# A change to a kernel

A Trainium2 kernel in raw Bass. Each change is traced through the code before it is run; then its result is given, and at the end why.

## The inputs

From the reference program:

~~~python
D_MODEL = 1024
BATCH = 1
SEQ = 256
DEPTH = 1
RET_HEADS = 8
RET_DK = 64
RET_DV = 128
DN_HEADS = 8
DN_DK = 128
DN_DV = 128
CHUNK = 128
SHORT_CONV = 4
FFN_CONV = 3
D_FF = 2816
ROPE_BASE = 10000.0
EPS = 1e-6
GN_EPS = 1e-5
RET_QK = RET_HEADS * RET_DK
RET_V = RET_HEADS * RET_DV
DN_QK = DN_HEADS * DN_DK
DN_V = DN_HEADS * DN_DV
SPLITS = (RET_QK, RET_QK, RET_V, RET_V, DN_QK, DN_QK, DN_V, DN_V, DN_HEADS, DN_HEADS, D_MODEL, D_MODEL)
D_IN = sum(SPLITS)
DN_CONV_CH = 2 * DN_QK + DN_V
DEPTH_2 = 2
N_META = 16
N_MIXERS = 2
EXPAND = 2
D_INNER = EXPAND * D_MODEL
RMS_EPS = 1e-6
N_RWKV_LAYERS = (DEPTH_2 + 1) // 2
N_MLA_LAYERS = DEPTH_2 // 2
RWKV_HEAD = 64
RWKV_HEADS = D_INNER // RWKV_HEAD
DECAY_LORA = 64
AAA_LORA = 64
RWKV_WIDTHS = (D_INNER, D_INNER, D_INNER, D_INNER, DECAY_LORA, AAA_LORA)
N_LERP = len(RWKV_WIDTHS)
RWKV_IN = sum(RWKV_WIDTHS)
GN_EPS_2 = 64e-5
MLA_HEADS = 16
QK_NOPE = 128
QK_ROPE = 64
V_HEAD = 128
Q_LORA = 512
KV_LORA = 256
Q_BLOCK = 128
def setup_inputs(seed=0):
    out = dict(first_inputs(seed))
    for name, value in second_inputs(seed + 1).items():
        if name != "x":
            out[name + "_2"] = value
    return out
def setup_inputs(seed=0):
    import zlib
    import numpy as np
    out = dict(_drawn_inputs(seed))
    spreads = {}
    factors = {'ffn_conv_b': 3.617,
     'rwkv_k_k_2': 3.21,
     'rwkv_ln_w_2': 2.977,
     'mla_q_norm_2': 5.043,
     'mla_kv_norm_2': 3.786,
     'rwkv_ln_b_2': 3.705}
    for name, (base, spread) in spreads.items():
        noise = np.random.default_rng([zlib.crc32(name.encode()), seed]).standard_normal(out[name].shape)
        drawn = base * np.exp(spread * noise) if base else spread * noise
        out[name] = __import__('jax').numpy.asarray(drawn.astype(out[name].dtype))
    for name, factor in factors.items():
        out[name] = (out[name] * factor).astype(out[name].dtype)
    return out
~~~

## The kernel

This version passes the check below. Parts that the changes do not touch are left out, as marked.

~~~python
from contextlib import ExitStack
import numpy as np
import concourse.bass as bass
from concourse import mybir
F32 = mybir.dt.float32
ALU = mybir.AluOpType
ACT = mybir.ActivationFunctionType
AX_X = mybir.AxisListType.X
P = 128
D = 1024
DT = D // P
T1 = 256
META = 16
T2 = T1 + META
H1 = 8
CH = 128
DFF = 2816
FT = DFF // P
# ... lines 19 to 26 stand in the diff
LEVELS = 7
EPS = 1e-6
GN_EPS = 1e-5
# ... lines 30 to 37 stand in the diff
RW_G, RW_WLO = 3 * INNER, 4 * INNER
MLA_CKV, MLA_ROPE, MLA_G = 512, 768, 832
# ... lines 40 to 90 left out
def constants():
# ... lines 92 to 103 left out
    for l in range(LEVELS):
        s = 1 << l
        lv[l] = ((i // s) % 2 == 1) & ((j // s) == (i // s) - 1)
    out["levels"] = lv.transpose(1, 0, 2).reshape(P, -1)
    sel = np.zeros((P, H1, P))
# ... lines 109 to 119 stand in the diff
    ang = (np.arange(T2, dtype=f)[None, :] * inv[lane % 32][:, None]).astype(f).astype(np.float64)
    sign = np.where(lane < 32, -1.0, 1.0)[:, None]
    out["cos"], out["sin"] = np.cos(ang), np.sin(ang) * sign
    neg = -3.0e38
    m = np.zeros((P, 384))
# ... lines 125 to 143 left out
def build(nc, xT, metaT, wstream, vecs, consts, decays, wdbda, wlora, outT):
    ctx = ExitStack()
    with ctx:
        def sb(name, shape):
            return ctx.enter_context(nc.sbuf_tensor(name, shape, F32))
        sems = {}
        def S(name):
            if name not in sems:
                sems[name] = ctx.enter_context(nc.semaphore(name))
            return sems[name]
        loaded = [S(f"weights_loaded{i}") for i in range(SLOTS)]
        ring = sb("ring", [P, SLOTS * CB * P])
        h = sb("h", [P, DT, T2])
        u = sb("u", [P, DT, T2])
        vec = sb("vec", [P, NVEC])
        con = sb("con", [P, NCONST])
# ... lines 160 to 170 stand in the diff
            elif len(dims) == 3:
                v = v.rearrange("p (a b c) -> p a b c", a=dims[0], b=dims[1])
            elif len(dims) == 4:
                v = v.rearrange("p (a b c d) -> p a b c d", a=dims[0], b=dims[1], c=dims[2])
            taken[0] = at + n
            return v
# ... lines 177 to 213 left out
        down = area(taken[0], 8, T1)
        xs = area(0, 4, DT, T2)
# ... lines 216 to 237 stand in the diff
        ckvn = area(taken[0], 2, T2)
        kr = area(taken[0], 2, T2)
# ... lines 240 to 248 left out
        bank = [ctx.enter_context(nc.psum_tensor(f"bank{i}", [P, 512], F32)) for i in range(8)]
        def C(name, n=P, rows_=P):
            return con[0:rows_, COFF[name]:COFF[name] + n]
        def V(name, t, rows_=P):
            return vec[0:rows_, VOFF[name] + t:VOFF[name] + t + 1]
        def eps_col(i):
# ... lines 255 to 260 stand in the diff
        block = ctx.enter_context(nc.Block())
        outputs = gemm_sizes()
        starts = np.cumsum([0] + outputs)
        assert starts[-1] == NBLOCKS, (starts[-1], NBLOCKS)
        last_reader = [int(np.searchsorted(starts, min((c + 1) * CB, NBLOCKS), side="left")) for c in range(NCHUNKS)]
# ... lines 266 to 268 left out
        def _(sp):
            sp.dma_start(h[:, :, META:], xT).then_inc(S("x_loaded"), 16)
            sp.dma_start(vec[:, :], vecs).then_inc(S("vec_loaded"), 16)
            sp.dma_start(con[:, :], consts).then_inc(S("con_loaded"), 16)
            for c in range(NCHUNKS):
                if c >= SLOTS:
                    sp.wait_ge(S("proj_done"), order_ids[last_reader[c - SLOTS] - 1])
                sp.dma_start(ring[:, (c % SLOTS) * CB * P:(c % SLOTS + 1) * CB * P], wstream[c])\
                  .then_inc(loaded[c % SLOTS], 16)
# ... lines 278 to 281 left out
            sp.dma_start(outT, h[:, :, META:]).then_inc(S("out_stored"), 16)
            sp.wait_ge(S("out_stored"), 16)
        @block.tensor
        def _(pe):
# ... lines 286 to 288 left out
            def weights(width=1):
                b = blk[0]
                c = b // CB
                if c > seen[0]:
                    seen[0] = c
                    pe.wait_ge(loaded[c % SLOTS], 16 * (c // SLOTS + 1))
                at = (b % (CB * SLOTS)) * P
                blk[0] += width
                return ring[:, at:at + width * P]
            def free_bank():
                if pn[0] >= 2:
                    pe.wait_ge(S("proj_taken"), pn[0] - 1)
# ... lines 301 to 381 left out
                ins = nc.tensor.matmul(bank[3][:, 8 * j:8 * j + 8], rows[0:8, r, c * CH:(c + 1) * CH], C("ident", 8, 8),
                                       start=True, stop=True)
            ins.then_inc(S("cols_done"), 1)
            pe.wait_ge(S("l2_done"), 8)
            for g in range(4):
# ... lines 387 to 401 left out
                        nc.tensor.matmul(bank[6][:, m * P:(m + 1) * P], conv[:, 16 + hd, t], C("ident"), start=True, stop=True)
                        ins = nc.tensor.matmul(bank[7][:, m * P:(m + 1) * P], conv[:, hd, t], C("ident"), start=True, stop=True)
# ... lines 404 to 407 left out
                    ins = nc.tensor.matmul(bank[3][:, m * P:(m + 1) * P], AMd[:, 0, m, :], C("ident"), start=True, stop=True)
# ... lines 409 to 446 left out
                nc.tensor.matmul(bank[6][:, :], C("mean128"), sq2, start=True, stop=True).then_inc(S("dn_var"), 1)
# ... lines 448 to 465 left out
            pe.wait_ge(S("lerped"), 1)
# ... lines 467 to 474 left out
            def lora(j, p):
                b = free_bank()
                r = slice(64 * j, 64 * j + 64)
# ... lines 478 to 573 stand in the diff
            norm(DT, T2)
            pe.wait_ge(S("u_ready"), 3)
# ... lines 576 to 580 left out
            pe.wait_ge(S("proj_taken"), pn[0])
            nc.tensor.matmul(bank[3][:, 0:T2], C("perm"), kr[:, 0, :], start=True, stop=True).then_inc(S("kr_swapped"), 1)
# ... lines 583 to 594 left out
            def swap_q(hd):
                pe.wait_ge(S("proj_taken"), raw_ready[hd])
# ... lines 597 to 601 left out
            for hd in range(AH):
# ... lines 603 to 605 left out
                pe.wait_ge(S("proj_taken"), in_ready[hd])
# ... lines 607 to 623 left out
                    ins = nc.tensor.matmul(o, src, C("ident", n, n), start=True, stop=True)
# ... lines 625 to 639 left out
        def _(act):
            taken_n = [0]
            chain = [0]
            def link(ins):
                chain[0] += 1
                ins.then_inc(S("act_chain"), 1)
                act.wait_ge(S("act_chain"), chain[0])
# ... lines 647 to 716 left out
            for g in range(4):
# ... lines 718 to 726 left out
                for i in range(2):
# ... lines 728 to 732 left out
                    ins = nc.scalar.activation(kbg[:, i, :], bank[7][:, (2 * i + 1) * P:(2 * i + 2) * P], ACT.Copy,
                                               scale=cols[:, 40 + hd:41 + hd])
# ... lines 735 to 740 left out
                nc.scalar.activation(vn0, bank[2][:, 256:512], ACT.Copy).then_inc(S("dn_wv_taken"), 1)
                act.wait_ge(S("dn_s"), g + 1)
                nc.scalar.activation(S1, bank[3][:, 0:256], ACT.Copy).then_inc(S("dn_s_taken"), 1)
                act.wait_ge(S("dn_v1"), g + 1)
                nc.scalar.activation(vn1, bank[4][:, 0:256], ACT.Copy).then_inc(S("dn_v1_taken"), 1)
                act.wait_ge(S("dn_o"), g + 1)
                nc.scalar.activation(sq2, bank[5][:, :], ACT.Square).then_inc(S("dn_o_sq"), 1)
                act.wait_ge(S("dn_var"), g + 1)
                nc.scalar.activation(rn2, bank[6][:, :], ACT.Sqrt, bias=eps_col(0)).then_inc(S("dn_sd"), 1)
# ... lines 750 to 777 left out
            act.wait_ge(S("proj_done"), order_ids[taken_n[0]])
            i = taken_n[0]
            taken_n[0] += 1
# ... lines 781 to 789 stand in the diff
                    take(g, ACT.Sigmoid, n=T2, bias=V("rwkv_a0_2", p))
                elif j == 5:
# ... lines 792 to 837 stand in the diff
            act.wait_ge(S("proj_taken"), taken_n[0])
# ... lines 839 to 846 left out
            act.wait_ge(S("proj_taken"), taken_n[0])
# ... lines 848 to 863 left out
            for hd in range(AH):
# ... lines 865 to 870 left out
                nc.scalar.activation(pr2[0:META, pb, :], pr2[0:META, pb, :], ACT.Exp, scale=SCALE_A, bias=nm[0:META, pb, 5:6],
                                     accum_out=nm[0:META, pb, 8:9]).then_inc(S("at_exp"), 1)
                act.wait_ge(S("at_pT"), hd + 1)
                nc.scalar.activation(pT[:, pb, 0:416], bank[6][:, 0:416], ACT.Copy)
                nc.scalar.activation(pT[0:META, pb, 416:432], bank[6][0:META, 416:432], ACT.Copy).then_inc(S("at_pT_taken"), 1)
# ... lines 876 to 880 left out
        def _(dve):
            chain = [0]
            V_ = nc.vector
            def link(ins):
                chain[0] += 1
                ins.then_inc(S("dve_chain"), 1)
                dve.wait_ge(S("dve_chain"), chain[0])
# ... lines 888 to 903 left out
            for s, first in enumerate((8, 0, 16)):
                dve.wait_ge(S("proj_taken"), 12 + 8 * (s + 1))
                for tap in (3, 0, 1, 2):
                    for b in range(8):
                        w = V("dn_conv_w", tap * 24 + first + b)
                        src, dst = raw[:, 8 * s + b, tap:tap + T1], conv[:, 8 * s + b, :]
# ... lines 910 to 1014 left out
            V_.tensor_tensor(h[:, :, META:], h[:, :, META:], conv[:, 0:8, :], ALU.add).then_inc(S("h_ready"), 1)
# ... lines 1016 to 1019 left out
            for m in range(FT + 1):
                if m < FT:
                    s = 2 * (m % 2)
                    dve.wait_ge(S("proj_taken"), 92 + 2 * m + 2)
# ... lines 1024 to 1026 left out
                    for tap in (2, 0, 1):
                        for j in range(2):
                            w = V("ffn_conv_w", tap * 44 + j * FT + m)
                            src, dst = up[:, s + j, tap:tap + T1], upc[:, s + j, :]
# ... lines 1031 to 1043 left out
            dve.wait_ge(S("proj_taken"), n0 + 8)
            V_.tensor_tensor(h[:, :, META:], h[:, :, META:], down, ALU.add).then_inc(S("h_ready"), 1)
# ... lines 1046 to 1048 left out
            norm([u[:, t, :] for t in range(DT)], [h[:, t, :] for t in range(DT)],
                 [V("norm_pre_2", t) for t in range(DT)], T2, None)
            V_.tensor_scalar(dx[:, :, 0:1], u[:, :, 0:1], -1.0, None, ALU.mult)
            link(V_.tensor_tensor(dx[:, :, 1:], u[:, :, 0:T2 - 1], u[:, :, 1:], ALU.subtract))
            for row, dst in ((4, xs_wa[:, 0]), (5, xs_wa[:, 1]), (1, xs[:, 0]), (0, xs[:, 1]), (2, xs[:, 2]), (3, xs[:, 3])):
                for t in range(DT):
# ... lines 1055 to 1125 stand in the diff
                     [V("norm_post_2", 8 * layer + t) for t in range(DT)], T2, None)
                V_.tensor_tensor(h[:, :, :], h[:, :, :], mo, ALU.add).then_inc(S(out_signal), 1)
# ... lines 1128 to 1139 left out
            V_.tensor_tensor(kr[:, 1, :], kr[:, 1, :], kr[:, 0, :], ALU.add).then_inc(S("kr_ready"), 1)
            def rotate_q(hd):
# ... lines 1142 to 1145 left out
                V_.tensor_tensor(q[:, 2, :], q[:, 1, :], q[:, 0, :], ALU.add).then_inc(S("qr_ready"), 1)
            rotate_q(0)
            for hd in range(AH):
# ... lines 1149 to 1155 left out
                V_.tensor_tensor(pr2[0:META, pb, :], bank[4][0:META, 0:T2], C("amask2", T2, META), ALU.add).then_inc(S("at_masked"), 1)
# ... lines 1157 to 1161 left out
                V_.tensor_scalar(nm[0:META, pb, 5:6], nm[0:META, pb, 2:3], -SCALE_A, None, ALU.mult).then_inc(S("at_max"), 1)
# ... lines 1163 to 1167 left out
                V_.tensor_scalar(pr2[0:META, pb, :], pr2[0:META, pb, :], nm[0:META, pb, 11:12], None, ALU.mult).then_inc(S("at_probs"), 1)
# ... lines 1169 to 1174 left out
        def _(pool):
            for g in range(4):
                pool.wait_ge(S("dn_A"), g + 1)
                for l in range(LEVELS):
                    if l >= 2:
                        pool.wait_ge(S("dn_y"), 6 * g + l - 2) if l >= 3 else pool.wait_ge(S("dn_step"), 7 * g + 1)
                    elif g >= 1:
# ... lines 1182 to 1193 stand in the diff
    n += [DT]
    for p in range(PAIRS):
# ... lines 1196 to 1202 left out
def kernel(**inputs):
# ... lines 1204 to 1208 left out
    for b, (w, r0, pieces) in enumerate(weight_order()):
        at = 0
# ... lines 1211 to 1240 left out
~~~

## The check

Each version is built for the chip and then run in the instruction-level simulator with its race detector on. The run must end, and the outputs must be finite and agree with the reference within bounds. A version can fail by a data race, a semaphore race, a deadlock, NaN or inf, wrong values, a read of memory that it has not written, or a refusal by the build. The simulator fills memory that was never written with NaN and refuses most reads of bytes that still belong to an earlier tile.

## Change 1, to the kernel above

~~~diff
--- before.py
+++ after.py
@@ -19,8 +19,7 @@
 RH = 32
 RN = 64
 PAIRS = RH // 2
-RC = 68
-NRC = T2 // RC
+RCH = [(0, META), (META, CH), (META + CH, CH)]
 INNER = 2048
 IT = INNER // P
 AH = 16
@@ -30,8 +29,9 @@
 GN_EPS_2 = 64e-5
 DECAY_C = float(np.exp(-0.5))
 SCALE_A = float(192 ** -0.5)
+ARENA = 29870
 CB = 16
-SLOTS = 8
+SLOTS = 7
 SPLITS = (512, 512, 1024, 1024, 1024, 1024, 1024, 1024, 8, 8, 1024, 1024)
 OFF = [int(v) for v in np.cumsum((0,) + SPLITS)]
 O_RQ, O_RK, O_RV, O_RG, O_DQ, O_DK, O_DV, O_DZ, O_DB, O_DA, O_GR, O_GD = OFF[:12]
@@ -109,11 +109,14 @@
     for h in range(H1):
         sel[h, h] = 1
     out["sel"] = sel.reshape(P, -1)
-    st, ca = (i > j)[:RC, :RC], (i >= j)[:RC, :RC]
-    m1, m2 = np.zeros((P, 2, RC)), np.zeros((P, 2, RC))
-    m1[:RC, 0], m1[:RC, 1], m2[:RC, 0], m2[:RC, 1] = st, -1.0 * ca, st, ca
-    out["mask_bk"] = np.concatenate([m1.reshape(P, -1), m2.reshape(P, -1)], axis=1)
-    out["reset"] = np.broadcast_to((np.arange(T2) % RC != 0) * 1.0, (P, T2))
+    for name, n in (("mask_rw", P), ("mask_rw0", META)):
+        m = np.zeros((P, 4, n))
+        m[:n, 0] = m[:n, 2] = (i > j)[:n, :n]
+        m[:n, 3] = (i >= j)[:n, :n]
+        m[:, 1] = -m[:, 3]
+        out[name] = m.reshape(P, -1)
+    starts = [t for t, _ in RCH]
+    out["reset"] = np.broadcast_to(~np.isin(np.arange(T2), starts) * 1.0, (P, T2))
     out["eps"] = np.broadcast_to(np.array([EPS, GN_EPS, GN_EPS_2]), (P, 3))
     inv = (f(10000.0) ** (-np.arange(0, 64, 2, dtype=f) / f(64))).astype(f)
     lane = np.arange(P) % 64
@@ -160,11 +163,11 @@
         sq = sb("sq", [P, DT, T2])
         sd = sb("sd", [P, T2])
         rs = sb("rs", [P, T2])
-        arena = sb("arena", [P, 27500])
+        arena = sb("arena", [P, ARENA])
         taken = [0]
         def area(at, *dims):
             n = int(np.prod(dims))
-            assert at + n <= 27500, (at, n)
+            assert at + n <= ARENA, (at, n)
             v = arena[:, at:at + n]
             if len(dims) == 2:
                 v = v.rearrange("p (a b) -> p a b", a=dims[0])
@@ -216,22 +219,33 @@
         dx = area(8704, DT, T2)
         xs_wa = area(8704 + 2176, 2, DT, T2)
         yo = area(8704, PAIRS, T2)
-        lo = area(8704 + 6528, T2)
+        cs, dd, Wc, kk2, sdk, kp = [area(13056 + i * T2, T2) for i in range(6)]
+        Wi, Wp, tk, kkn = cs, dd, kk2, sdk
+        lo = area(15232, T2)
+        gin = area(taken[0], 2, 6, T2)
         wl = area(taken[0], INNER)
-        gin = area(taken[0], 2, 6, T2)
-        f_off = taken[0]
-        cs, dd, Wc, Wi, Wp, kk2, sdk, kkn, kp, tk = [area(f_off + i * T2, T2) for i in range(10)]
-        ar = area(taken[0], 2, T2)
+        ar = area(taken[0], 2, 2, T2)
         bk = area(taken[0], 2, T2)
-        GG = area(taken[0], NRC, 2, 4 * RC)
-        AMr = area(f_off, 8, RC)
-        AMr2 = area(f_off + 5 * T2, 8, RC)
+        GG = area(taken[0], 2, 4, 4 * P)
+        G0 = area(taken[0], 2, 2, 4 * META)
+        tok = area(taken[0], 2, 3, 3, P)
+        bonv = area(taken[0], 2, T2)
+        sqr, sdn = rs[:, :], sd[:, :]
+        mids, fcol = area(taken[0], 2), area(taken[0], 2, 2)
         sqf = sq[:, :, :].rearrange("p a b -> p (a b)")
         uf = u[:, :, :].rearrange("p a b -> p (a b)")
-        Tr, Ur, Yr = [sqf[:, i * 8 * RC:(i + 1) * 8 * RC].rearrange("p (a b) -> p a b", a=8) for i in range(3)]
-        Zs, nSA, S0 = [sqf[:, 24 * RC + i * P:24 * RC + (i + 1) * P] for i in range(3)]
-        tok = uf[:, 0:NRC * 3 * P].rearrange("p (a b c) -> p a b c", a=NRC, b=3)
-        bon, ys = [uf[:, NRC * 3 * P + i * T2:NRC * 3 * P + (i + 1) * T2] for i in range(2)]
+        def four(flat, at):
+            return flat[:, at:at + 4 * P].rearrange("p (a b) -> p a b", a=4)
+        Ur = [four(uf, 0), four(uf, 512)]
+        Tr = four(uf, 1024)
+        Yr = [four(uf, 1536), four(sqf, 0)]
+        AMr = [four(sqf, 512), four(sqf, 1024)]
+        Zs, nSA = sqf[:, 1536:1664], sqf[:, 1664:1792]
+        S0 = uf[:, 2048:2176]
+        ys = sqf[:, 1792:1792 + T2]
+        T0, Y0, = [area(taken[0], 2, META) for _ in range(2)]
+        U0 = [area(taken[0], 2, META) for _ in range(2)]
+        AM0 = [area(taken[0], 2, META) for _ in range(2)]
         cq = area(0, 4, T2)
         ckv = area(taken[0], 2, T2)
         cqn = area(taken[0], 4, T2)
@@ -255,6 +269,10 @@
             return con[:, COFF["eps"] + i:COFF["eps"] + i + 1]
         levels = con[:, COFF["levels"]:COFF["levels"] + LEVELS * P].rearrange("p (l n) -> p l n", l=LEVELS)
         sel = con[:, COFF["sel"]:COFF["sel"] + H1 * P].rearrange("p (l n) -> p l n", l=H1)
+        def parts(ap, l, odd):
+            return ap.rearrange("p m (b e s) -> p m b e s", e=2, s=1 << l)[:, :, :, odd, :]
+        def packed(ap, l):
+            return ap.rearrange("p (m b s) -> p m b s", m=4, s=1 << l)
         def over(ap, n):
             r, c = ap.shape
             return ap.unsqueeze(1).to_broadcast([r, n, c])
@@ -478,96 +496,155 @@
                 nc.tensor.matmul(b[:, 0:T2], wl[r, p * P:(p + 1) * P], lo[r, :], start=True, stop=True)\
                     .then_inc(S("proj_done"), 1)
             def rwkv_project(p, j):
-                if j == 0 and p >= 1:
-                    pass
+                if p >= PAIRS:
+                    return
                 if j < 2:
                     lora(j, p)
                 else:
                     project(lambda k: xs[:, j - 2, k, :], DT, T2)
+            def grams(p, c):
+                t0, n = RCH[c]
+                t = slice(t0, t0 + n)
+                banks = ((5, 6), (2, 3), (4, 7))[c]
+                for i in range(2):
+                    for j in range(2):
+                        r = slice(64 * j, 64 * j + 64)
+                        ins = nc.tensor.matmul(bank[banks[j]][0:n, i * 2 * n:(i + 1) * 2 * n], bk[r, i, t], ar[r, p % 2, :, t],
+                                               start=True, stop=True)
+                ins.then_inc(S("rw_grams"), 1)
+            def to_tokens(p, c, b):
+                t0, n = RCH[c]
+                for j, src in enumerate((gin[:, p % 2, 4, :], bk[:, 1, :], bk[:, 0, :])):
+                    ins = nc.tensor.transpose(bank[b][0:n, j * P:(j + 1) * P], src[:, t0:t0 + n], C("ident"))
+                ins.then_inc(S("rw_toks"), 1)
+            def gram_of(p, c, j, i):
+                n = RCH[c][1]
+                g = G0[0:n, p % 2, j, :] if c == 0 else GG[:, p % 2, 2 * (c - 1) + j, :]
+                return g[:, i * n:(i + 1) * n]
+            def chain_z(p, c):
+                t0, n = RCH[c]
+                t = slice(t0, t0 + n)
+                if c >= 1:
+                    pe.wait_ge(S("rw_state_taken"), 2 * p + c)
+                    nc.tensor.matmul(bank[5][0:n, 0:P], ar[:, p % 2, 0, t], S0, start=True, stop=False)
+                for j in range(2):
+                    f = slice(64 * j, 64 * j + 64)
+                    ins = nc.tensor.matmul(bank[5][0:n, f], gram_of(p, c, j, 2), tok[0:n, p % 2, c, 0, f],
+                                           start=c == 0, stop=c == 0 or j == 1)
+                ins.then_inc(S("rw_z"), 1)
+                if c >= 1:
+                    nc.tensor.matmul(bank[7][:, t], S0, ar[:, p % 2, 1, t], start=True, stop=False).then_inc(S("rw_s0_read"), 1)
+            def chain_sa(p, c):
+                n = RCH[c][1]
+                pe.wait_ge(S("rw_z_taken"), 3 * p + c + 1)
+                for j in range(2):
+                    f = slice(64 * j, 64 * j + 64)
+                    inv = U0[p % 2][0:n, j, :] if c == 0 else Ur[p % 2][:, 2 * (c - 1) + j, :]
+                    ins = nc.tensor.matmul(bank[6][0:n, f], inv, Zs[0:n, f], start=True, stop=True)
+                ins.then_inc(S("rw_sa"), 1)
+            def chain_y(p, c):
+                t0, n = RCH[c]
+                t = slice(t0, t0 + n)
+                pe.wait_ge(S("rw_sa_taken"), 3 * p + c + 1)
+                if c < 2:
+                    nc.tensor.matmul(bank[5][:, 0:P], tok[0:n, p % 2, c, 1, :], tok[0:n, p % 2, c, 0, :], start=True, stop=False)
+                    nc.tensor.matmul(bank[5][:, 0:P], tok[0:n, p % 2, c, 2, :], nSA[0:n, :], start=False, stop=True)\
+                        .then_inc(S("rw_state"), 1)
+                for j in range(2):
+                    f = slice(64 * j, 64 * j + 64)
+                    nc.tensor.matmul(bank[7][f, t], nSA[0:n, f], gram_of(p, c, j, 1), start=c == 0, stop=False)
+                    ins = nc.tensor.matmul(bank[7][f, t], tok[0:n, p % 2, c, 0, f], gram_of(p, c, j, 3), start=False, stop=True)
+                ins.then_inc(S("rw_yc"), 1)
+            def center(p):
+                pe.wait_ge(S("rw_ys"), p + 1)
+                nc.tensor.matmul(bank[5][:, 0:T2], C("center64"), ys, start=True, stop=True).then_inc(S("rw_centered"), 1)
+            def variance(p):
+                pe.wait_ge(S("rw_sq"), p + 1)
+                nc.tensor.matmul(bank[6][:, 0:T2], C("mean64"), sqr, start=True, stop=True).then_inc(S("rw_var"), 1)
             pe.wait_ge(S("proj_taken"), pn[0])
             pe.wait_ge(S("wl_loaded"), 16)
-            for j in range(6):
+            for j in range(5):
                 rwkv_project(0, j)
             for p in range(PAIRS):
                 pe.wait_ge(S("rw_kk2"), p + 1)
                 nc.tensor.matmul(bank[2][:, 0:T2], C("ones64"), kk2, start=True, stop=True).then_inc(S("rw_kksum"), 1)
+                if p >= 2:
+                    variance(p - 2)
+                rwkv_project(p, 5)
+                for j in range(3):
+                    rwkv_project(p + 1, j)
                 pe.wait_ge(S("rw_feats"), p + 1)
-                nc.tensor.matmul(bank[2][:, 0:T2], C("ones64"), tk, start=True, stop=True).then_inc(S("rw_bonus"), 1)
-                vcur = gin[:, p % 2, 4, :]
-                for c in range(NRC):
-                    t = slice(c * RC, (c + 1) * RC)
-                    if c >= 1:
-                        pe.wait_ge(S("rw_grams_taken"), 4 * p + c)
-                    for i in range(2):
-                        for j in range(2):
-                            r = slice(64 * j, 64 * j + 64)
-                            ins = nc.tensor.matmul(bank[3 + j][0:RC, i * 2 * RC:(i + 1) * 2 * RC], bk[r, i, t], ar[r, :, t],
-                                                   start=True, stop=True)
-                    ins.then_inc(S("rw_grams"), 1)
-                    if c >= 1:
-                        pe.wait_ge(S("rw_toks_taken"), 4 * p + c)
-                    for j, src in enumerate((vcur, bk[:, 1, :], bk[:, 0, :])):
-                        ins = nc.tensor.matmul(bank[7][0:RC, j * P:(j + 1) * P], src[:, t], C("ident"), start=True, stop=True)
-                    ins.then_inc(S("rw_toks"), 1)
+                if p >= 2:
+                    pe.wait_ge(S("rw_pair_done"), p - 1)
+                nc.tensor.matmul(bank[3][:, 0:T2], C("ones64"), tk, start=True, stop=True).then_inc(S("rw_bonus"), 1)
+                grams(p, 0)
+                pe.wait_ge(S("rw_bonus_taken"), p + 1)
+                grams(p, 1)
+                grams(p, 2)
+                pe.wait_ge(S("rw_grams_taken"), 3 * p + 1)
+                to_tokens(p, 1, 5)
+                to_tokens(p, 2, 6)
+                pe.wait_ge(S("rw_toks_taken"), 3 * p + 1)
+                to_tokens(p, 0, 5)
+                am, T, U, Y = AMr, Tr, Ur[p % 2], Yr
                 pe.wait_ge(S("rw_mask"), 7 * p + 1)
-                pe.wait_ge(S("rw_grams_taken"), 4 * p + 4)
-                for m in range(8):
-                    ins = nc.tensor.matmul(bank[5 + m // 4][0:RC, (m % 4) * RC:(m % 4 + 1) * RC], AMr[0:RC, m, :],
-                                           C("ident", RC, RC), start=True, stop=True)
+                pe.wait_ge(S("rw_grams_taken"), 3 * p + 3)
+                for m in range(4):
+                    nc.tensor.transpose(bank[2][:, m * P:(m + 1) * P], am[0][:, m, :], C("ident"))
+                for j in range(2):
+                    ins = nc.tensor.transpose(bank[3][0:META, j * META:(j + 1) * META], AM0[0][0:META, j, :], C("ident", META, META))
                 ins.then_inc(S("rw_first"), 1)
                 for l in range(1, LEVELS):
+                    short = l < 4
                     pe.wait_ge(S("rw_mask"), 7 * p + l + 1)
                     pe.wait_ge(S("rw_step"), 7 * p + l)
-                    am = (AMr, AMr2)[l % 2]
-                    for m in range(8):
-                        ins = nc.tensor.matmul(bank[3 + m // 4][0:RC, (m % 4) * RC:(m % 4 + 1) * RC], am[0:RC, m, :],
-                                               Tr[0:RC, m, :], start=True, stop=True)
+                    for m in range(4):
+                        ins = nc.tensor.matmul(bank[2][:, m * 64:(m + 1) * 64], am[l % 2][:, m, :],
+                                               parts(T[:, m:m + 1, :], l, 0)[:, 0], start=True, stop=True)
+                    if short:
+                        for j in range(2):
+                            ins = nc.tensor.matmul(bank[2][0:META, 256 + j * META:256 + (j + 1) * META], AM0[l % 2][0:META, j, :],
+                                                   T0[0:META, j, :], start=True, stop=True)
                     ins.then_inc(S("rw_y"), 1)
-                    if p + 1 < PAIRS:
-                        rwkv_project(p + 1, l - 1)
+                    if l == 1:
+                        pe.wait_ge(S("rw_toks_taken"), 3 * p + 3)
+                    if p >= 1:
+                        (chain_z, chain_y)[(l - 1) % 2](p - 1, (l - 1) // 2)
                     pe.wait_ge(S("rw_y_taken"), 6 * p + l)
                     if l < LEVELS - 1:
-                        for m in range(8):
-                            nc.tensor.matmul(bank[5 + m // 4][0:RC, (m % 4) * RC:(m % 4 + 1) * RC], Ur[0:RC, m, :],
-                                             Yr[0:RC, m, :], start=True, stop=True)
-                    for m in range(8):
-                        ins = nc.tensor.matmul(bank[3 + m // 4][0:RC, (m % 4) * RC:(m % 4 + 1) * RC], Yr[0:RC, m, :],
-                                               Ur[0:RC, m, :], start=True, stop=True)
+                        for m in range(4):
+                            nc.tensor.matmul(bank[3][:, m * 64:(m + 1) * 64], U[:, m, :],
+                                             parts(Y[l % 2][:, m:m + 1, :], l, 0)[:, 0], start=True, stop=True)
+                        if short:
+                            for j in range(2):
+                                nc.tensor.matmul(bank[3][0:META, 256 + j * META:256 + (j + 1) * META], U0[p % 2][0:META, j, :],
+                                                 Y0[0:META, j, :], start=True, stop=True)
+                    for m in range(4):
+                        ins = nc.tensor.matmul(bank[4][:, m * 64:(m + 1) * 64], Y[l % 2][:, m, :],
+                                               parts(U[:, m:m + 1, :], l, 1)[:, 0], start=True, stop=True)
+                    if short:
+                        for j in range(2):
+                            ins = nc.tensor.matmul(bank[4][0:META, 256 + j * META:256 + (j + 1) * META], Y0[0:META, j, :],
+                                                   U0[p % 2][0:META, j, :], start=True, stop=True)
                     ins.then_inc(S("rw_delta"), 1)
-                pe.wait_ge(S("rw_step"), 7 * p + 7)
-                pe.wait_ge(S("rw_toks_taken"), 4 * p + 4)
-                for c in range(NRC):
-                    t = slice(c * RC, (c + 1) * RC)
-                    if c >= 1:
-                        pe.wait_ge(S("rw_state_taken"), 3 * p + c)
-                        nc.tensor.matmul(bank[7][:, t], S0, ar[:, 1, t], start=True, stop=False)
-                        nc.tensor.matmul(bank[5][0:RC, 0:P], ar[:, 0, t], S0, start=True, stop=False)
-                    for j in range(2):
-                        f = slice(64 * j, 64 * j + 64)
-                        ins = nc.tensor.matmul(bank[5][0:RC, f], GG[0:RC, c, j, 2 * RC:3 * RC], tok[0:RC, c, 0, f],
-                                               start=c == 0, stop=c == 0 or j == 1)
-                    ins.then_inc(S("rw_z"), 1)
-                    pe.wait_ge(S("rw_z_taken"), 4 * p + c + 1)
-                    for j in range(2):
-                        f = slice(64 * j, 64 * j + 64)
-                        ins = nc.tensor.matmul(bank[6][0:RC, f], Ur[0:RC, 2 * c + j, :], Zs[0:RC, f], start=True, stop=True)
-                    ins.then_inc(S("rw_sa"), 1)
-                    pe.wait_ge(S("rw_sa_taken"), 4 * p + c + 1)
-                    if c < NRC - 1:
-                        nc.tensor.matmul(bank[3][:, 0:P], tok[0:RC, c, 1, :], tok[0:RC, c, 0, :], start=True, stop=False)
-                        nc.tensor.matmul(bank[3][:, 0:P], tok[0:RC, c, 2, :], nSA[0:RC, :], start=False, stop=True)\
-                            .then_inc(S("rw_state"), 1)
-                    for j in range(2):
-                        f = slice(64 * j, 64 * j + 64)
-                        nc.tensor.matmul(bank[7][f, t], nSA[0:RC, f], GG[0:RC, c, j, RC:2 * RC], start=c == 0, stop=False)
-                        ins = nc.tensor.matmul(bank[7][f, t], tok[0:RC, c, 0, f], GG[0:RC, c, j, 3 * RC:4 * RC], start=False,
-                                               stop=True)
-                    ins.then_inc(S("rw_yc"), 1)
-                pe.wait_ge(S("rw_ys"), p + 1)
-                nc.tensor.matmul(bank[3][:, 0:T2], C("center64"), ys, start=True, stop=True).then_inc(S("rw_centered"), 1)
-                pe.wait_ge(S("rw_sq"), p + 1)
-                nc.tensor.matmul(bank[4][:, 0:T2], C("mean64"), kk2, start=True, stop=True).then_inc(S("rw_var"), 1)
-                pe.wait_ge(S("rw_pair_done"), p + 1)
+                    if p >= 1 and l % 2 == 1:
+                        chain_sa(p - 1, (l - 1) // 2)
+                    if l == 2:
+                        rwkv_project(p + 1, 3)
+                    if l == 4:
+                        rwkv_project(p + 1, 4)
+                if p >= 1:
+                    center(p - 1)
+            pe.wait_ge(S("rw_step"), 7 * PAIRS)
+            variance(PAIRS - 2)
+            pe.wait_ge(S("rw_pair_done"), PAIRS - 1)
+            for c in range(3):
+                chain_z(PAIRS - 1, c)
+                chain_sa(PAIRS - 1, c)
+                chain_y(PAIRS - 1, c)
+            center(PAIRS - 1)
+            variance(PAIRS - 1)
+            pe.wait_ge(S("rw_pair_done"), PAIRS)
             for _m in range(8):
                 project(lambda k: yo[:, k, :], IT, T2)
             norm(DT, T2)
@@ -781,9 +858,12 @@
             nc.scalar.activation(lo[0:64, :], bank[i % 2][0:64, 0:T2], ACT.Tanh)
             nc.scalar.activation(lo[64:128, :], bank[i % 2][64:128, 0:T2], ACT.Copy).then_inc(S("proj_taken"), 1)
             def take_rwkv(p, j):
+                if p >= PAIRS:
+                    return
                 g = gin[:, p % 2, j, :]
                 if j == 0 and p >= 2:
-                    act.wait_ge(S("rw_pair_done"), p - 1)
+                    act.wait_ge(S("rw_toks_taken"), 3 * p - 3)
+                    act.wait_ge(S("rw_bonus_taken"), p - 1)
                 if j == 0:
                     take(g, ACT.Sigmoid, n=T2, bias=V("rwkv_w0_2", p))
                 elif j == 1:
@@ -792,46 +872,88 @@
                     take(g, ACT.Silu, n=T2)
                 else:
                     take(g, n=T2)
-            for j in range(6):
+            k_taken = {}
+            def chain_z(p, c):
+                n = RCH[c][1]
+                act.wait_ge(S("rw_z"), 3 * p + c + 1)
+                nc.scalar.activation(Zs[0:n, :], bank[5][0:n, 0:P], ACT.Copy).then_inc(S("rw_z_taken"), 1)
+            def chain_sa(p, c):
+                n = RCH[c][1]
+                act.wait_ge(S("rw_sa"), 3 * p + c + 1)
+                if c >= 1 or p >= 1:
+                    act.wait_ge(S("rw_yc"), 3 * p + c)
+                nc.scalar.activation(nSA[0:n, :], bank[6][0:n, 0:P], ACT.Copy).then_inc(S("rw_sa_taken"), 1)
+            def take_ys(p):
+                act.wait_ge(S("rw_yc"), 3 * p + 3)
+                if p >= 1:
+                    act.wait_ge(S("rw_centered"), p)
+                nc.scalar.activation(ys, bank[7][:, 0:T2], ACT.Copy).then_inc(S("rw_ys"), 1)
+            def square(p):
+                act.wait_ge(S("rw_centered"), p + 1)
+                if p >= 1:
+                    act.wait_ge(S("rw_var"), p)
+                nc.scalar.activation(sqr, bank[5][:, 0:T2], ACT.Square).then_inc(S("rw_sq"), 1)
+            def deviation(p):
+                act.wait_ge(S("rw_var"), p + 1)
+                if p >= 1:
+                    act.wait_ge(S("rw_pair_done"), p)
+                nc.scalar.activation(sdn, bank[6][:, 0:T2], ACT.Sqrt, bias=eps_col(2)).then_inc(S("rw_sd"), 1)
+            for j in range(5):
                 take_rwkv(0, j)
+                if j == 2:
+                    k_taken[0] = taken_n[0]
             for p in range(PAIRS):
                 g = gin[:, p % 2]
-                act.wait_ge(S("proj_taken"), taken_n[0])
+                act.wait_ge(S("proj_taken"), k_taken[p])
                 if p >= 1:
-                    act.wait_ge(S("rw_pair_done"), p)
+                    act.wait_ge(S("rw_bonus"), p)
                 nc.scalar.activation(kk2, g[:, 2, :], ACT.Square, scale=V("rwkv_k_k_2", p)).then_inc(S("rw_kk2"), 1)
+                if p >= 2:
+                    square(p - 2)
+                act.wait_ge(S("rw_cs"), p + 1)
+                link(nc.scalar.activation(Wc, cs, ACT.Exp, scale=-DECAY_C))
+                nc.scalar.activation(Wi, cs, ACT.Exp, scale=DECAY_C)
+                nc.scalar.activation(fcol[:, p % 2], fcol[:, p % 2], ACT.Exp, scale=-DECAY_C)
+                nc.scalar.activation(Wp, dd, ACT.Exp, scale=-DECAY_C).then_inc(S("rw_w"), 1)
                 act.wait_ge(S("rw_kksum"), p + 1)
                 nc.scalar.activation(sdk, bank[2][:, 0:T2], ACT.Sqrt).then_inc(S("rw_kksd"), 1)
-                act.wait_ge(S("rw_cs"), p + 1)
-                nc.scalar.activation(Wc, cs, ACT.Exp, scale=-DECAY_C)
-                nc.scalar.activation(Wi, cs, ACT.Exp, scale=DECAY_C)
-                nc.scalar.activation(Wp, dd, ACT.Exp, scale=-DECAY_C).then_inc(S("rw_w"), 1)
-                act.wait_ge(S("rw_bonus"), p + 1)
-                nc.scalar.activation(bon, bank[2][:, 0:T2], ACT.Copy).then_inc(S("rw_bonus_taken"), 1)
-                for c in range(NRC):
-                    act.wait_ge(S("rw_toks"), 4 * p + c + 1)
-                    nc.scalar.activation(tok[0:RC, c, 0:2, :], bank[7][0:RC, 0:256], ACT.Copy)
-                    nc.scalar.activation(tok[0:RC, c, 2, :], bank[7][0:RC, 256:384], ACT.Copy, scale=-1.0)\
+                if p >= 2:
+                    deviation(p - 2)
+                take_rwkv(p, 5)
+                for j in range(3):
+                    take_rwkv(p + 1, j)
+                k_taken[p + 1] = taken_n[0]
+                for i, c in enumerate((1, 2, 0)):
+                    n = RCH[c][1]
+                    act.wait_ge(S("rw_toks"), 3 * p + i + 1)
+                    b = bank[(5, 6, 5)[i]]
+                    nc.scalar.activation(tok[0:n, p % 2, c, 0:2, :], b[0:n, 0:256], ACT.Copy)
+                    nc.scalar.activation(tok[0:n, p % 2, c, 2, :], b[0:n, 256:384], ACT.Copy, scale=-1.0)\
                         .then_inc(S("rw_toks_taken"), 1)
                 for l in range(1, LEVELS):
                     act.wait_ge(S("rw_y"), 6 * p + l)
-                    nc.scalar.activation(Yr[0:RC, 0:4, :], bank[3][0:RC, 0:4 * RC], ACT.Copy)
-                    nc.scalar.activation(Yr[0:RC, 4:8, :], bank[4][0:RC, 0:4 * RC], ACT.Copy).then_inc(S("rw_y_taken"), 1)
-                    if p + 1 < PAIRS:
-                        take_rwkv(p + 1, l - 1)
-                for c in range(NRC):
-                    act.wait_ge(S("rw_z"), 4 * p + c + 1)
-                    nc.scalar.activation(Zs[0:RC, :], bank[5][0:RC, 0:P], ACT.Copy).then_inc(S("rw_z_taken"), 1)
-                    act.wait_ge(S("rw_sa"), 4 * p + c + 1)
-                    if c >= 1:
-                        act.wait_ge(S("rw_yc"), 4 * p + c)
-                    nc.scalar.activation(nSA[0:RC, :], bank[6][0:RC, 0:P], ACT.Copy).then_inc(S("rw_sa_taken"), 1)
-                act.wait_ge(S("rw_yc"), 4 * p + 4)
-                nc.scalar.activation(ys, bank[7][:, 0:T2], ACT.Copy).then_inc(S("rw_ys"), 1)
-                act.wait_ge(S("rw_centered"), p + 1)
-                nc.scalar.activation(kk2, bank[3][:, 0:T2], ACT.Square).then_inc(S("rw_sq"), 1)
-                act.wait_ge(S("rw_var"), p + 1)
-                nc.scalar.activation(sdk, bank[4][:, 0:T2], ACT.Sqrt, bias=eps_col(2)).then_inc(S("rw_sd"), 1)
+                    act.wait_ge(S("rw_y_zero"), 6 * p + l)
+                    if l < 4:
+                        nc.scalar.activation(Y0[0:META].rearrange("p a b -> p (a b)"), bank[2][0:META, 256:288], ACT.Copy)
+                    nc.scalar.activation(parts(Yr[l % 2], l, 0), packed(bank[2][:, 0:256], l), ACT.Copy).then_inc(S("rw_y_taken"), 1)
+                    if p >= 1:
+                        if l % 2 == 1:
+                            chain_z(p - 1, (l - 1) // 2)
+                            chain_sa(p - 1, (l - 1) // 2)
+                    if l == 2:
+                        take_rwkv(p + 1, 3)
+                    if l == 4:
+                        take_rwkv(p + 1, 4)
+                if p >= 1:
+                    take_ys(p - 1)
+            square(PAIRS - 2)
+            deviation(PAIRS - 2)
+            for c in range(3):
+                chain_z(PAIRS - 1, c)
+                chain_sa(PAIRS - 1, c)
+            take_ys(PAIRS - 1)
+            square(PAIRS - 1)
+            deviation(PAIRS - 1)
             act.wait_ge(S("rw_pair_done"), PAIRS)
             for b in range(8):
                 take(mo[:, b, :], n=T2)
@@ -1055,71 +1177,85 @@
                     ins = V_.scalar_tensor_tensor(out=dst[:, t, :], in0=dx[:, t, :], scalar=V("rwkv_mu_2", row * 8 + t),
                                                   in1=u[:, t, :], op0=ALU.mult, op1=ALU.add)
             ins.then_inc(S("lerped"), 1)
-            link(V_.memset(S0, 0.0))
+            dve.wait_ge(S("lerped"), 1)
             p0 = n0 + 8 + 1
+            def finish(p):
+                dve.wait_ge(S("rw_sd"), p + 1)
+                link(V_.reciprocal(sdn, sdn))
+                link(V_.scalar_tensor_tensor(out=sdn, in0=bank[5][:, 0:T2], scalar=V("rwkv_ln_w_2", p), in1=sdn, op0=ALU.mult, op1=ALU.mult))
+                link(V_.scalar_tensor_tensor(out=sdn, in0=sdn, scalar=V("rwkv_ln_b_2", p), in1=bonv[:, p % 2, :], op0=ALU.add, op1=ALU.add))
+                dve.wait_ge(S("proj_taken"), p0 + 6 * p + 6)
+                V_.tensor_tensor(yo[:, p, :], sdn, gin[:, p % 2, 5, :], ALU.mult).then_inc(S("rw_pair_done"), 1)
+            def chain_state(p, c):
+                dve.wait_ge(S("rw_state"), 2 * p + c + 1)
+                if c == 1:
+                    link(V_.tensor_tensor(S0, S0, bank[5][:, 0:P], ALU.add))
+                elif p >= 1:
+                    dve.wait_ge(S("rw_s0_read"), 2 * p)
+                V_.scalar_tensor_tensor(out=S0, in0=S0 if c else bank[5][:, 0:P], scalar=fcol[:, p % 2, c:c + 1], in1=C("ones64"),
+                                        op0=ALU.mult, op1=ALU.mult).then_inc(S("rw_state_taken"), 1)
             for p in range(PAIRS):
                 sg, a, k, r, v, g = [gin[:, p % 2, j, :] for j in range(6)]
-                dve.wait_ge(S("proj_taken"), p0 + 6 * p + 6)
+                dve.wait_ge(S("proj_taken"), p0 + 6 * p + 5)
                 link(V_.tensor_tensor_scan(cs, C("reset", T2), sg, 0.0, ALU.mult, ALU.add))
+                link(V_.tensor_copy(mids, cs[:, META + 63:META + 63 + CH + 1:CH]))
+                long_cs = cs[:, META:].rearrange("p (c t) -> p c t", c=2)
+                link(V_.tensor_tensor(long_cs, long_cs, mids.unsqueeze(2).to_broadcast([P, 2, CH]), ALU.subtract))
+                V_.tensor_tensor(fcol[:, p % 2], cs[:, META - 1:META + CH:CH], mids, ALU.add)
                 V_.tensor_tensor(dd, cs, sg, ALU.subtract).then_inc(S("rw_cs"), 1)
                 link(V_.tensor_scalar(kp, a, 1.0, V("rwkv_k_a_2", p), ALU.subtract, ALU.mult))
                 link(V_.scalar_tensor_tensor(out=kp, in0=kp, scalar=1.0, in1=k, op0=ALU.add, op1=ALU.mult))
                 dve.wait_ge(S("rw_kksd"), p + 1)
+                V_.scalar_tensor_tensor(out=tk, in0=r, scalar=V("rwkv_r_k_2", p), in1=kp, op0=ALU.mult, op1=ALU.mult)
                 link(V_.tensor_scalar(kkn, sdk, 1e-12, None, ALU.max))
                 link(V_.reciprocal(kkn, kkn))
                 link(V_.scalar_tensor_tensor(out=kkn, in0=k, scalar=V("rwkv_k_k_2", p), in1=kkn, op0=ALU.mult, op1=ALU.mult))
                 dve.wait_ge(S("rw_w"), p + 1)
-                V_.tensor_tensor(ar[:, 0, :], kkn, Wp, ALU.mult)
-                V_.tensor_tensor(ar[:, 1, :], r, Wc, ALU.mult)
-                V_.tensor_tensor(bk[:, 1, :], kp, Wi, ALU.mult)
-                link(V_.tensor_tensor(bk[:, 0, :], kkn, a, ALU.mult))
-                V_.tensor_tensor(bk[:, 0, :], bk[:, 0, :], Wi, ALU.mult)
-                V_.scalar_tensor_tensor(out=tk, in0=r, scalar=V("rwkv_r_k_2", p), in1=kp, op0=ALU.mult, op1=ALU.mult)\
-                    .then_inc(S("rw_feats"), 1)
-                for c in range(NRC):
-                    dve.wait_ge(S("rw_grams"), 4 * p + c + 1)
+                V_.tensor_tensor(bk[:, 0, :], kkn, a, ALU.mult)
+                V_.tensor_tensor(ar[:, p % 2, 0, :], kkn, Wp, ALU.mult)
+                V_.tensor_tensor(ar[:, p % 2, 1, :], r, Wc, ALU.mult)
+                link(V_.tensor_tensor(bk[:, 1, :], kp, Wi, ALU.mult))
+                V_.tensor_tensor(bk[:, 0, :], bk[:, 0, :], Wi, ALU.mult).then_inc(S("rw_feats"), 1)
+                if p >= 2:
+                    finish(p - 2)
+                dve.wait_ge(S("rw_bonus"), p + 1)
+                V_.tensor_tensor(bonv[:, p % 2, :], bank[3][:, 0:T2], v, ALU.mult).then_inc(S("rw_bonus_taken"), 1)
+                for c in range(3):
+                    n = RCH[c][1]
+                    dve.wait_ge(S("rw_grams"), 3 * p + c + 1)
                     for j in range(2):
-                        ins = V_.tensor_tensor(GG[0:RC, c, j, :], bank[3 + j][0:RC, 0:4 * RC], C("mask_bk", 4 * RC, RC), ALU.mult)
+                        if c == 0:
+                            ins = V_.tensor_tensor(G0[0:n, p % 2, j, :], bank[5 + j][0:n, 0:4 * n], C("mask_rw0", 4 * n, n), ALU.mult)
+                        else:
+                            b = ((2, 3), (4, 7))[c - 1][j]
+                            ins = V_.tensor_tensor(GG[:, p % 2, 2 * (c - 1) + j, :], bank[b][:, :], C("mask_rw", 4 * P), ALU.mult)
                     ins.then_inc(S("rw_grams_taken"), 1)
-                idr = over(C("ident", RC, RC), 8)
+                U = Ur[p % 2]
                 dve.wait_ge(S("rw_mask"), 7 * p + 1)
-                V_.tensor_tensor(Ur[0:RC], idr, AMr[0:RC], ALU.subtract)
+                V_.tensor_tensor(U, over(C("ident"), 4), AMr[0], ALU.subtract)
+                id0 = over(C("ident", META, META), 2)
+                V_.tensor_tensor(U0[p % 2][0:META], id0, AM0[0][0:META], ALU.subtract)
                 dve.wait_ge(S("rw_first"), p + 1)
-                for q in range(2):
-                    ins = V_.tensor_tensor(Tr[0:RC, 4 * q:4 * q + 4], idr[:, 0:4], bank[5 + q][0:RC, 0:4 * RC].rearrange("p (a b) -> p a b", a=4), ALU.subtract)
-                ins.then_inc(S("rw_step"), 1)
+                V_.tensor_tensor(T0[0:META], id0, bank[3][0:META, 0:2 * META].rearrange("p (a b) -> p a b", a=2), ALU.subtract)
+                V_.tensor_tensor(Tr, over(C("ident"), 4), bank[2][:, :].rearrange("p (a b) -> p a b", a=4), ALU.subtract)\
+                    .then_inc(S("rw_step"), 1)
                 dve.wait_ge(S("rw_step"), 7 * p + 1)
                 for l in range(1, LEVELS):
                     dve.wait_ge(S("rw_delta"), 6 * p + l)
-                    for M, b in (((Tr, 5), (Ur, 3)) if l < LEVELS - 1 else ((Ur, 3),)):
-                        for q in range(2):
-                            m4 = M[0:RC, 4 * q:4 * q + 4]
-                            ins = V_.tensor_tensor(m4, m4, bank[b + q][0:RC, 0:4 * RC].rearrange("p (a b) -> p a b", a=4), ALU.subtract)
-                    ins.then_inc(S("rw_step"), 1)
+                    if l < 4:
+                        for M, b in ((T0, 3), (U0[p % 2], 4)):
+                            V_.tensor_tensor(M[0:META], M[0:META], bank[b][0:META, 256:256 + 2 * META].rearrange("p (a b) -> p a b", a=2),
+                                             ALU.subtract)
+                    if l < LEVELS - 1:
+                        V_.tensor_tensor(parts(Tr, l, 0), parts(Tr, l, 0), packed(bank[3][:, 0:256], l), ALU.subtract)
+                    V_.tensor_tensor(parts(U, l, 1), parts(U, l, 1), packed(bank[4][:, 0:256], l), ALU.subtract).then_inc(S("rw_step"), 1)
+                    if p >= 1 and l in (2, 4):
+                        chain_state(p - 1, l // 2 - 1)
                     dve.wait_ge(S("rw_step"), 7 * p + 1 + l)
-                for c in range(NRC - 1):
-                    dve.wait_ge(S("rw_state"), 3 * p + c + 1)
-                    end = (c + 1) * RC - 1
-                    for j in range(2):
-                        r2 = slice(64 * j, 64 * j + 64)
-                        if c == 0:
-                            pass
-                        else:
-                            ins = V_.tensor_tensor(S0[r2, r2], S0[r2, r2], bank[3][r2, r2], ALU.add)
-                    if c > 0:
-                        link(ins)
-                    for j in range(2):
-                        r2 = slice(64 * j, 64 * j + 64)
-                        src = bank[3] if c == 0 else S0
-                        ins = V_.tensor_scalar(S0[r2, r2], src[r2, r2], Wc[r2, end:end + 1], None, ALU.mult)
-                    ins.then_inc(S("rw_state_taken"), 1)
-                    dve.wait_ge(S("rw_state_taken"), 3 * p + c + 1)
-                dve.wait_ge(S("rw_sd"), p + 1)
-                link(V_.reciprocal(sdk, sdk))
-                link(V_.scalar_tensor_tensor(out=kkn, in0=bank[3][:, 0:T2], scalar=V("rwkv_ln_w_2", p), in1=sdk, op0=ALU.mult, op1=ALU.mult))
-                link(V_.tensor_tensor(kp, bon, v, ALU.mult))
-                link(V_.scalar_tensor_tensor(out=kp, in0=kkn, scalar=V("rwkv_ln_b_2", p), in1=kp, op0=ALU.add, op1=ALU.add))
-                V_.tensor_tensor(yo[:, p, :], kp, g, ALU.mult).then_inc(S("rw_pair_done"), 1)
+            finish(PAIRS - 2)
+            for c in range(2):
+                chain_state(PAIRS - 1, c)
+            finish(PAIRS - 1)
             n1 = p0 + 6 * PAIRS
             def post(layer, out_signal):
                 norm([mo[:, t, :] for t in range(DT)], [mo[:, t, :] for t in range(DT)],
@@ -1182,12 +1318,20 @@
                         pool.wait_ge(S("dn_out"), g)
                     nc.gpsimd.tensor_tensor(AMd[:, l % 2], ATd, over(levels[:, l, :], 4), ALU.mult).then_inc(S("dn_mask"), 1)
             for p in range(PAIRS):
-                pool.wait_ge(S("rw_grams_taken"), 4 * p + 4)
+                pool.wait_ge(S("rw_grams_taken"), 3 * p + 3)
                 for l in range(LEVELS):
-                    if l >= 2:
-                        pool.wait_ge(S("rw_y"), 6 * p + l - 2) if l >= 3 else pool.wait_ge(S("rw_step"), 7 * p + 1)
-                    nc.gpsimd.tensor_tensor((AMr, AMr2)[l % 2][0:RC], GG[0:RC, :, :, 0:RC].rearrange("p c j t -> p (c j) t"),
-                                            over(levels[0:RC, l, 0:RC], 8), ALU.mult).then_inc(S("rw_mask"), 1)
+                    if l == 2:
+                        pool.wait_ge(S("rw_step"), 7 * p + 1)
+                    if l >= 3:
+                        pool.wait_ge(S("rw_y"), 6 * p + l - 2)
+                    if l < 4:
+                        nc.gpsimd.tensor_tensor(AM0[l % 2][0:META], G0[0:META, p % 2, :, 0:META],
+                                                over(levels[0:META, l, 0:META], 2), ALU.mult)
+                    nc.gpsimd.tensor_tensor(AMr[l % 2], GG[:, p % 2, :, 0:P], over(levels[:, l, :], 4), ALU.mult).then_inc(S("rw_mask"), 1)
+                    if l >= 1:
+                        if l >= 3:
+                            pool.wait_ge(S("rw_delta"), 6 * p + l - 2)
+                        nc.gpsimd.memset(parts(Yr[l % 2], l, 1), 0.0).then_inc(S("rw_y_zero"), 1)
 DN_SCALE = 128 ** -0.5
 def gemm_sizes():
     n = [DT] * 8 + [0, 4 * DT] * 2 + [DT] * 56 + [DT] * 24 + [DT] * (2 * FT) + [FT] * 8
~~~

### Trace

1. Hunks, in order.
- Constants: `RCH = [(0,16),(16,128),(144,128)]` replaces four chunks of 68; `ARENA = 29870`, `SLOTS = 7`.
- Masks: `mask_rw`, `mask_rw0` and a `reset` built from the chunk starts.
- Arena: new limit. RWKV views are relaid: `Wi`=`cs`, `Wp`=`dd`, `tk`=`kk2`, `kkn`=`sdk`, `sqr`=`rs`, `sdn`=`sd`. `ar`, `GG`, `G0`, `tok`, `bonv`, `fcol`, `U0` and `Ur` are doubled by pair.
- `parts` and `packed` helpers are added.
- PE: pair p's recurrence (`chain_z/sa/y`, `center`) moves into iteration p+1 and `variance` into p+2. Banks 2 to 7 are reassigned and the projections spread out.
- ACT: matching copies. The `take_rwkv` gate becomes `rw_toks_taken` and `rw_bonus_taken`.
- DVE: `finish(p - 2)`, `chain_state(p - 1, ...)`, midpoint-shifted decays.
- Pool: masks on the new shapes, plus zeroing of `Yr`.

2. Arena offsets: `lo` ends at 15504, `gin` at 18768, `wl` at 20816, `ar` at 21904, `bk` at 22448, `GG` at 26544, `G0` at 26800, `tok` at 29104, `bonv` at 29648, `mids`/`fcol` at 29654, and the 16-row tiles (six 32-wide areas) at 29846. That is below 29870. The arena grows 9480 bytes, the ring shrinks 8192, and the masks grow by 576 - 272 = 304 words, 1216 bytes, so the net is +2504 bytes. `NCONST` and `NVEC` are in omitted lines, so the total cannot be formed.

3. Is the ring still consumed in stream order? PE issues (0,0..4), then for each p: (p,5), (p+1,0..2), (p+1,3), (p+1,4). That is pair-major, as before. ACT takes in the same order, and p+1 = 16 returns early on both sides. The slot period is 112 blocks, and slot, load and wait all use `SLOTS`. This closes.

4. Decay arithmetic. `mids` takes columns 79 and 207. After the subtraction, `fcol` is cs[15]+mid1 and (cs[143]-mid1)+mid2, which moves a state from one chunk's scale to the next's. `chain_state` for c=0 overwrites all of `S0` from bank 5 times `ones64`, so the dropped memset leaves no unwritten read; `S0` is first read at c=1, after `rw_state_taken`. ACT writes `Wi` over `cs` only after `link(...Wc...)`, and DVE has finished `dd` by `rw_cs`. These close.

5. Bank 5 and 6 reuse at p=2. `center(0)` fills bank 5 at the end of iteration 1 and `variance(0)` fills bank 6 in iteration 2. `grams(2, 0)` overwrites both, behind `pe.wait_ge(S("rw_pair_done"), p - 1)`, value 1, which `finish(0)` raises after its bank 5 read and after ACT's bank 6 read. In the level loop, `rw_toks_taken` at 3p+3 precedes `chain_z`. Bank 2 goes from `sdk` to `grams(p,1)` through `rw_kksd`, then `rw_feats`. These close.

6. Can the pair pipeline deadlock? In iteration 2, ACT's `square(0)` needs `rw_centered` 1, raised by PE in iteration 1. `deviation(0)` needs `rw_var` 1, issued by PE before `rw_feats`. `finish(0)` needs `rw_sd` 1. None of them waits on a later step of itself, and the tail follows the same order. No cycle is seen.

7. Reuse of `gin`, the buffer whose gate was loosened. Before, pair p's j=0 waited on `rw_pair_done` at p-1, so every column of pair p-2 had been consumed. Now j=0 waits on `rw_toks_taken` 3p-3 and `rw_bonus_taken` p-1. Those cover columns 0 to 4, because the features, the bonus product (`v`) and the token transposes of pair p-2 are done by then. Column 5 has a later reader: `V_.tensor_tensor(yo[:, p, :], sdn, gin[:, p % 2, 5, :], ALU.mult)` in `finish`, now run as `finish(p - 2)` in iteration p. Does anything hold the new writer of column 5 back until that read?

8. Trace at p=2.
- ACT: `kk2`, `square(0)`, the exponentials after `rw_cs` 3, `sdk` after `rw_kksum` 3, `deviation(0)` raising `rw_sd` to 1, then `take_rwkv(p, 5)`. That is a Silu into `gin[:, 0, 5, :]`; the j==5 branch has no extra wait, and the added gate is under `j == 0`. The printed wait in `take` is `proj_done`.
- DVE: after `rw_cs` 3 come the features and `rw_feats`, then `finish(0)`: wait `rw_sd` 1, a reciprocal, two linked operations, and finally the read of `gin[:, 0, 5, :]`, expecting pair 0's gate.
- The address is the same, since 2 % 2 = 0 % 2.

9. Possible indirect orders.
- `proj_done` for (2,5) comes from PE's `rwkv_project(p, 5)`, directly after `variance(0)`. Its `free_bank` waits on `proj_taken` and its `weights` on chunk loads; neither depends on `finish(0)`.
- PE's wait on `rw_pair_done` 1 stands after `rwkv_project(p, 5)` and after (3,0..2), so it cannot gate that projection.
- `deviation(0)` skips its `rw_pair_done` wait; for larger p, `deviation(p-2)` waits only for value p-2, which is `finish(p-3)`.
- `rw_cs` 3 orders ACT only after DVE work that precedes `finish(0)`.
- `finish`'s own wait, `p0 + 6 * p + 6` with p=0, guards pair 0's write of the column, not its overwrite by pair 2.

So ACT's write and DVE's read are unordered. The Trainium skill's architecture page says engines run in parallel and synchronize only through semaphores. The case recurs for p = 2 to 15. Where the Silu lands first, pair 0 is also gated by pair 2's values.

10. Remaining places, briefly. `ar[p % 2]` is rewritten after DVE's wait on `rw_delta` at level 6 of p-1, which follows pair p-2's last reads on PE, so it closes. `Yr` zeroing at level l waits for `rw_delta` l-2, the last PE reader of that parity; ACT waits `rw_y_zero` before writing the other half. `bk` is protected by `rw_first`. These hold.

11. Weighing: the layout fits its own assertion, the banks are handed over and the waits make progress. The unordered pair on `gin[:, p % 2, 5, :]` depends on no timing: no semaphore path joins ACT's Silu for pair p to `finish(p - 2)`'s read, and the race detector should meet it at p=2. Wrong values would only follow from it. The forecast is a data race.

Verdict before the run: it fails with a data race (chance of passing: 5 in 100).

### Result

The version failed with a data race.

~~~text
RaceCondition: Single-core race (core 0)
READ(arena) without proper synchronization with prior op WRITE(arena) which is Activation instruction #388, but this READ is only synchronized with Activation instructions through #387.
Prior Instruction I-8108 : ACT Activation wait:S[proj_done]>=163 out=[dt.float32@arena_set+16864:[[29870, 128], [1, 272]]] in=[dt.float32@bank0_set:[[512, 128], [1, 272]], 0, 1, 0] func=ActivationFunctionType.Silu  update:S[proj_taken]++1
Current Instruction I-10573 : DVE TensorTensor wait:S[proj_taken]>=151 out=[dt.float32@arena_set+8704:[[29870, 128], [1, 272]]] in=[dt.float32@sd_set:[[272, 128], [1, 272]], dt.float32@arena_set+16864:[[29870, 128], [1, 272]]] op=AluOpType.mult  update:S[rw_pair_done]++1
~~~

## Trying a fix

Steps 7 to 9 found this. At p=2, I-8108 is the Silu of `take_rwkv(2, 5)` and I-10573 the multiply in `finish(0)`; both use arena column 16864, `gin[:, 0, 5, :]`. The `proj_taken` wait at 151 covers only pair 0's write. The overwrite must wait for `rw_pair_done`.

~~~diff
--- before.py
+++ after.py
@@ -865,4 +865,6 @@
                     act.wait_ge(S("rw_toks_taken"), 3 * p - 3)
                     act.wait_ge(S("rw_bonus_taken"), p - 1)
+                if j == 5 and p >= 2:
+                    act.wait_ge(S("rw_pair_done"), p - 1)
                 if j == 0:
                     take(g, ACT.Sigmoid, n=T2, bias=V("rwkv_w0_2", p))
~~~

For pair p, `rw_pair_done` at p - 1 means that `finish(p - 2)` has read column 5 before the Silu overwrites it. No cycle is seen: ACT has already issued `rw_w`, `rw_kksd` and `deviation(p - 2)`, which are all that DVE needs from it to reach that signal. No count or space changes. The remaining risk is a second fault in the many reused banks and buffers, or wrong values; a recount of the printed handovers finds none. Chance of passing: 85 in 100.

The patched version passed the check.

The run confirms that making ACT's column 5 write wait for `finish(p - 2)` closes the reported race and makes no deadlock; the patched version was not run on a chip. The patch cures the fault. With two copies kept, the wait holds just the reuse, but ACT's gate Silu and the takes behind it can no longer run ahead of that read, and PE can stall behind them in `free_bank`. Before the run, `rw_w`, `rw_kksd` and `deviation(p - 2)` were called all that DVE needs from ACT; DVE also waits on `proj_taken`, whose counts come from takes that ACT issued earlier, so there is still no cycle.

## Why change 1 failed

The deciding rule is the Trainium skill's architecture page: engines synchronize only through semaphores, and unsynced access to the same memory is a real hazard.

Before the change, ACT waited on `rw_pair_done` both at j == 0 and before `kk2`, with each pair finished inside its own iteration, and this protected column 5. The change replaced these waits by ones that say nothing of that column.

On a chip. A chip could therefore multiply pair 0 by pair 2's gate (not run).

The trace in hindsight. The forecast was right for the real cause. Steps 7 to 9 decided it; steps 7 and 9 hold, and step 8 holds but for its sentence on `take`. The layout in step 2 recounts correctly.

Step 10 is false in part: "`Yr` zeroing at level l waits for `rw_delta` l-2" holds only from level 3, as `if l >= 3` shows; levels 1 and 2 rest on the earlier `rw_grams_taken` wait. Step 8 is false in "The printed wait in `take` is `proj_done`": the body of `take` is left out, and the printed ACT wait on `proj_done` belongs to the separate code that fills `lo`. The message shows the Silu carrying a wait on `proj_done`, and the reported race shows that no other wait orders it after that read. The space total left open in step 2 is settled: the build accepted it.

To carry over. When a consumer is moved a pipeline stage later and a reuse wait is loosened, list every column of the shared buffer with its last reader, and check that the copies span the new lifetime or that a wait covers that reader.
